# A change to a kernel

A Trainium2 kernel in raw Bass. Each change is traced through the code before it is run; then its result is given, and at the end why.

## The inputs

From the reference program:

~~~python
D_MODEL = 1024
BATCH = 1
SEQ = 512
DEPTH = 2
GRID_W = 64
CTX_LEN = 256
HEAD_DIM = 64
ATT_HEADS = (D_MODEL // 2) // HEAD_DIM
ATT_KV_HEADS = ATT_HEADS // 4
ATT_GROUP = ATT_HEADS // ATT_KV_HEADS
ATT_WIDTH = ATT_HEADS * HEAD_DIM
KV_WIDTH = ATT_KV_HEADS * HEAD_DIM
WINDOW = 128
BLOCK = 128
ROPE_BASE = 10000.0
RWKV_HEADS = (D_MODEL // 2) // HEAD_DIM
RWKV_WIDTH = RWKV_HEADS * HEAD_DIM
DECAY_LORA = 64
ICLR_LORA = 64
GATE_LORA = 128
MLP_HIDDEN = 4 * D_MODEL
N_EVEN = (DEPTH + 1) // 2
N_ODD = DEPTH // 2
NORM_EPS = 1e-6
GN_EPS = 64e-5
ATT_SPLITS = (ATT_WIDTH, KV_WIDTH, KV_WIDTH)
RWKV_SPLITS = (RWKV_WIDTH, RWKV_WIDTH, RWKV_WIDTH, DECAY_LORA, DECAY_LORA, ICLR_LORA, ICLR_LORA, GATE_LORA)
ATT_IN_WIDTH = ATT_WIDTH + 2 * KV_WIDTH
RWKV_IN_WIDTH = 3 * RWKV_WIDTH + 2 * DECAY_LORA + 2 * ICLR_LORA + GATE_LORA
AB_IN_WIDTH = ATT_IN_WIDTH + RWKV_IN_WIDTH
MIX_WIDTH = ATT_WIDTH + RWKV_WIDTH
F32 = jnp.float32
_drawn_inputs = setup_inputs
def setup_inputs(seed: int = 0) -> dict:
    key = jax.random.key(seed)
    ks = jax.random.split(key, 26)
    D = D_MODEL
    def nrm(k, shape, s):
        return jax.random.normal(k, shape, F32) * s
    return {
        'x': nrm(ks[0], (BATCH, SEQ, D), 1.0),
        'c': nrm(ks[1], (BATCH, D), 1.0),
        'ctx': nrm(ks[2], (BATCH, CTX_LEN, D), 1.0),
        'c_ctx': nrm(ks[3], (D,), 1.0),
        'mod_w': nrm(ks[4], (DEPTH, D, 6 * D), 0.5 * D ** -0.5),
        'mod_b': nrm(ks[5], (DEPTH, 6 * D), 0.02),
        'norm_g': 1.0 + nrm(ks[6], (DEPTH, 4, D), 0.02),
        'mlp_w1': nrm(ks[7], (DEPTH, D, MLP_HIDDEN), D ** -0.5),
        'mlp_w2': nrm(ks[8], (DEPTH, MLP_HIDDEN, D), MLP_HIDDEN ** -0.5),
        'ab_w_in': nrm(ks[9], (N_EVEN, D, AB_IN_WIDTH), D ** -0.5),
        'ab_w_out': nrm(ks[10], (N_EVEN, MIX_WIDTH, D), MIX_WIDTH ** -0.5),
        'att_sink': nrm(ks[11], (N_EVEN, ATT_HEADS), 0.5),
        'rwkv_mu': jax.random.uniform(ks[12], (N_EVEN, RWKV_IN_WIDTH), F32, 0.0, 1.0),
        'rwkv_w0': nrm(ks[13], (N_EVEN, 2, RWKV_WIDTH), 0.5),
        'rwkv_w2': nrm(ks[14], (N_EVEN, 2, DECAY_LORA, RWKV_WIDTH), 0.5 * DECAY_LORA ** -0.5),
        'rwkv_a0': nrm(ks[15], (N_EVEN, 2, RWKV_WIDTH), 0.5),
        'rwkv_a2': nrm(ks[16], (N_EVEN, 2, ICLR_LORA, RWKV_WIDTH), 0.5 * ICLR_LORA ** -0.5),
        'rwkv_g2': nrm(ks[17], (N_EVEN, GATE_LORA, RWKV_WIDTH), GATE_LORA ** -0.5),
        'rwkv_kk': 0.85 + nrm(ks[18], (N_EVEN, RWKV_WIDTH), 0.05),
        'rwkv_ka': 1.0 + nrm(ks[19], (N_EVEN, RWKV_WIDTH), 0.05),
        'rwkv_rk': nrm(ks[20], (N_EVEN, RWKV_HEADS, HEAD_DIM), 0.1),
        'rwkv_ln_w': 1.0 + nrm(ks[21], (N_EVEN, RWKV_WIDTH), 0.02),
        'rwkv_ln_b': nrm(ks[22], (N_EVEN, RWKV_WIDTH), 0.02),
        'conv_w_in': nrm(ks[23], (N_ODD, D, 3 * D), D ** -0.5),
        'conv_w': nrm(ks[24], (N_ODD, 3, D), 3.0 ** -0.5),
        'conv_w_out': nrm(ks[25], (N_ODD, D, D), D ** -0.5),
    }
def setup_inputs(seed=0):
    import zlib
    import numpy as np
    out = dict(_drawn_inputs(seed))
    spreads = {}
    factors = {'norm_g': 2.715,
     'att_sink': 64.0,
     'rwkv_w2': 2.894,
     'rwkv_kk': 61.21,
     'rwkv_ka': 2.758,
     'rwkv_ln_w': 38.814,
     'rwkv_ln_b': 34.924}
    for name, (base, spread) in spreads.items():
        noise = np.random.default_rng([zlib.crc32(name.encode()), seed]).standard_normal(out[name].shape)
        drawn = base * np.exp(spread * noise) if base else spread * noise
        out[name] = __import__('jax').numpy.asarray(drawn.astype(out[name].dtype))
    for name, factor in factors.items():
        out[name] = (out[name] * factor).astype(out[name].dtype)
    return out
~~~

## The kernel

This version passes the check below. Parts that the changes do not touch are left out, as marked.

~~~python
_PRM = [("modb0", 48), ("modb1", 48), ("g00", 8), ("g01", 8), ("g02", 8), ("g03", 8), ("g10", 8), ("g11", 8),
        ("g12", 8), ("g13", 8), ("mu", 15), ("w0", 8), ("a0", 8), ("kk", 4), ("ka", 4), ("rk", 4), ("lnw", 4),
        ("lnb", 4), ("cw", 24), ("sink", 8), ("c", 16)]
_CST = [("ident", 128), ("ones", 128), ("onesh", 128), ("scan", 768), ("upper", 64), ("upper_eq", 64), ("lower", 64),
        ("lvl1", 64), ("lvl1t", 64), ("eye64", 64), ("lvl", 5 * 64)]
_CSA = [("rot", 128), ("sel", 512), ("cos", 512), ("sin", 512), ("band_lo", 128), ("band_hi", 128)]
def _columns(table):
    at, out = 0, {}
    for name, n in table:
        out[name] = (at, n)
        at += n
    return out, at
# ... lines 13 to 19 left out
    for kv in range(2):
# ... lines 21 to 39 left out
def build(nc, A):
# ... lines 41 to 45 left out
    MUL, ADD, SUB, MAX, MIN = ALU.mult, ALU.add, ALU.subtract, ALU.max, ALU.min
    P = 128
    T = A["x"].shape[2]
    C = A["ctx"].shape[2]
    KT = A["x"].shape[1]
    N = C + T
# ... lines 52 to 55 left out
    PAIRS = 4
    Q = 64
    G = 2 * N // P
    GD = N // P
# ... lines 60 to 71 left out
    def sb(stack, name, shape, dt=F32):
        return stack.enter_context(nc.sbuf_tensor(own(name), shape, dt))
    def sems(stack, *names):
        return [stack.enter_context(nc.semaphore(own(n))) for n in names]
# ... lines 76 to 91 left out
    small = sb(top, "small", [P, 64])
    psum = [top.enter_context(nc.psum_tensor(f"bank{i}", [P, 1024], F32)) for i in range(4)]
    def bank(i, lo=0, hi=512):
        return psum[i // 2][:, (i % 2) * 512 + lo:(i % 2) * 512 + hi]
    def K(name, lo=0, hi=None):
# ... lines 97 to 101 left out
    def R(name, lo=0, hi=None):
        a, n = prm_at[name]
        return prm[:, a + lo:a + (n if hi is None else hi)]
    raw_loaded = sems(top, "raw_loaded0", "raw_loaded1")
    hi_ready = sems(top, "hi_ready0", "hi_ready1")
    split_ready = sems(top, "split_ready0", "split_ready1")
    mod_used = sems(top, "mod_used0", "mod_used1")
    tile_done = [sems(top, f"tile_done{s}0", f"tile_done{s}1") for s in range(2)]
    tile_free = [sems(top, f"tile_free{s}0", f"tile_free{s}1") for s in range(2)]
# ... lines 111 to 117 left out
            def _(pool):
                for s in stack_sems:
                    pool.sem_clear(s)
    def keep_warm(n, out, width=512):
        for _ in range(n):
            nc.tensor.matmul(out[:, 0:width], K("ones"), cst[:, 0:width], start=True, stop=True)
    def sp_load(sp, n, up=0):
        sp.dma_start(raw[n % 2][:].rearrange("p k m -> p (k m)"), A["w"][n + up]).then_inc(raw_loaded[n % 2], 16)
    def sp_next(sp, n, up=0):
        if is_mod(n):
            sp.wait_ge(mod_used[n % 2], nth(n) + up // 2)
        else:
            sp.wait_ge(split_ready[n % 2], nth(n) + up // 2)
        sp_load(sp, n + 2, up)
    def act_hi(act, n, W, up=0):
# ... lines 133 to 135 left out
        nc.scalar.activation(W[0][n % 2][:], raw[n % 2][:], ACT.Copy).then_inc(hi_ready[n % 2], 1)
# ... lines 137 to 144 left out
    def pe_block(pe, n, W, H, up=0, tiles=2, parts=((0, None),), ready=None, start_k=0):
        s = n % 2
        pe.wait_ge(split_ready[s], nth(n) + up // 2)
        for m in range(tiles):
            if nth(n) > 1:
                pe.wait_ge(tile_free[s][m], nth(n) - 1 + up // 2)
            for k in range(KT):
                if ready is not None and m == 0:
                    pe.wait_ge(*ready(k))
                for w, h in ((0, 0), (0, 1), (1, 0)):
                    for b, (lo, hi) in parts:
                        last = nc.tensor.matmul(bank(b(s, m), 0, hi - lo), W[w][s][:, k, m * P:(m + 1) * P],
                                                H[h][:, k, lo:hi], start=(k == 0 and w == h == 0),
# ... lines 158 to 162 left out
    mix = ExitStack()
    qT, rT = yb[:, 0:PAIRS, :], yb[:, PAIRS:KT, :]
    attT = qT
    kT = sb(mix, "kT", [P, PAIRS, N])
    vT = sb(mix, "vT", [P, PAIRS, N])
# ... lines 168 to 173 stand in the diff
    proj = ExitStack()
    hT = [sb(proj, f"h{i}", [P, KT, N], F32R) for i in range(2)]
    W = [[sb(proj, f"w{i}{s}", [P, KT, 256], F32R) for s in range(2)] for i in range(2)]
    both = ((lambda s, m: 2 * (2 * s + m), (C, N)), (lambda s, m: 2 * (2 * s + m) + 1, (0, C)))
    with ExitStack() as st:
        ctxT = kkT[:].rearrange("p a n -> p (a n)")[:, 0:KT * C].rearrange("p (k c) -> p k c", c=C)
# ... lines 180 to 182 left out
        S = sems(st, "const_in", "x_in", "csig", "cs_ready", "eps_ready", "mod_ready", "sq_ready", "sq_used",
# ... lines 184 to 189 left out
        with nc.Block() as block:
            @block.sync
            def _(sp):
                sp.dma_start(prm[:], A["prm"]).then_inc(const_in, 16)
                sp_load(sp, 0)
                sp_load(sp, 1)
                with sp.Fori(0, S_IN // 2) as turn:
                    n = 2 * turn
                    for s in range(2):
                        sp_next(sp, s, n)
                sp_next(sp, S_IN)
            @block.scalar
            def _(act):
                act.dma_start(x[:], A["x"]).then_inc(x_in, 16)
                act.dma_start(ctxT, A["ctx"]).then_inc(x_in, 16)
                act.dma_start(cst[:], A["cst"]).then_inc(x_in, 16)
# ... lines 206 to 239 left out
            def _(pe):
                def modulation(n):
                    pe.wait_ge(raw_loaded[n % 2], 16 * (n // 2 + 1))
                    at = (n % 2) * 256
# ... lines 244 to 267 left out
            def _(dve):
                link = Chain(dve, dve_chain)
                nc.vector.memset(small[:, 0:1], EPS)
                nc.vector.memset(small[:, 1:2], GN_EPS).then_inc(eps_ready, 1)
# ... lines 272 to 291 left out
                for k in range(0, KT, 2):
# ... lines 293 to 296 left out
                    for c, lo, hi in streams:
                        i = nc.vector.scalar_tensor_tensor(hT[1][:, k, lo:hi], hf[k % 4][:, lo:hi],
                                                           mod0[:, k, c:c + 1], hT[0][:, k, lo:hi].bitcast(F32), ADD,
# ... lines 300 to 302 left out
            def _(pool):
                for k in range(1, KT, 2):
                    if k == 5:
                        pool_lo(pool, S_IN, W)
                    pool.wait_ge(hhi_ready, k + 1)
                    nc.gpsimd.tensor_tensor(hT[1][:, k], hf[k % 4], hT[0][:, k].bitcast(F32), SUB)\
                        .then_inc(h_odd, 1)
# ... lines 310 to 319 stand in the diff
        NB = S_MOD - S_IN
        def acc(n, m, lo, hi):
            t = psum[2 * (n % 2) + m]
            return t[:, 512 + lo:512 + hi] if lo < C else t[:, lo - C:hi - C]
# ... lines 324 to 335 stand in the diff
                with pe.Fori(0, (NB - 3) // 2) as turn:
                    up = 2 * turn
                    for j in range(2):
                        pe_block(pe, S_IN + 2 + j, W, hT, up=up, parts=both)
                pe_block(pe, S_MOD - 1, W, hT, tiles=1, parts=both[:1])
                pe.sem_inc(tile_done[(S_MOD - 1) % 2][1], 1)
            @block.gpsimd
            def _(pool):
                with pool.Fori(0, (NB - 3) // 2) as turn:
                    up = 2 * turn
                    for j in range(2):
                        pool_lo(pool, S_IN + 2 + j, W, up)
                pool_lo(pool, S_MOD - 1, W)
            @block.scalar
            def _(act):
                for n in range(S_IN, S_MOD):
                    for m in range(2):
# ... lines 353 to 357 left out
                        d, first = dest[t]
# ... lines 359 to 362 left out
                        else:
                            j = t - 6
                            if j == 0:
                                act.wait_ge(mus_ready, 1)
                            if j >= 2:
                                act.wait_ge(pad_used, j - 1)
# ... lines 369 to 371 left out
                            i.then_inc(pad_ready, 1)
# ... lines 373 to 378 left out
                act.wait_ge(mixed, 15)
# ... lines 380 to 382 left out
            def _(dve):
                link = Chain(dve, dve_chain)
                for i in range(2):
                    nc.vector.memset(pad[i][:], 0.0)
                nc.vector.tensor_scalar(mus[:, 1, :], R("mu"), 0.5, None, MUL)
                link(nc.vector.tensor_scalar(mus[:, 0, :], R("mu"), -1.0, 1.0, MUL, ADD))
                dve.sem_inc(mus_ready, 1)
                for j in range(15):
                    n, m = S_IN + (j + 6) // 2, j % 2
# ... lines 392 to 412 stand in the diff
            @block.tensor
            def _(pe):
                for g in range(GD):
                    last = nc.tensor.transpose(psum[3][:, g * P:(g + 1) * P], kvT[:, 1, g * P:(g + 1) * P], K("ident"))
                last.then_inc(vt_done, 1)
                for p in range(PAIRS):
                    pe.wait_ge(ksq_ready, p + 1)
                    if p >= 2:
                        pe.wait_ge(knorm_used, p - 1)
                    for lo, hi in ((0, 512), (512, N)):
                        last = nc.tensor.matmul(psum[1 + p % 2][:, lo:hi], K("onesh"), sq[p % 2][:, lo:hi],
                                                start=True, stop=True)
                    last.then_inc(knorm_sum, 1)
            @block.scalar
            def _(act):
                for p in range(PAIRS):
                    act.wait_ge(knorm_sum, p + 1)
                    nc.scalar.activation(nrm[:, p, :], psum[1 + p % 2][:, 0:N], ACT.Sqrt).then_inc(knorm_used, 1)
                act.wait_ge(vt_done, 1)
                nc.scalar.activation(vtok[:].rearrange("p g c -> p (g c)"), psum[3][:, 0:N], ACT.Copy)
            @block.vector
            def _(dve):
                link = Chain(dve, dve_chain)
                for p in range(PAIRS):
                    if p >= 2:
                        dve.wait_ge(knorm_sum, p - 1)
                    nc.vector.tensor_scalar(kkT[:, p, :], kT[:, p, :], R("kk", p, p + 1), None, MUL)
                    link(nc.vector.tensor_scalar(sq[p % 2][:], kT[:, p, :], R("kk", p, p + 1), None, MUL))
# ... lines 441 to 449 stand in the diff
        kd = sb(st, "kd", [P, N])
        vS = sb(st, "vS", [P, GD, HD])
        qs = [sb(st, f"qs{i}", [P, T]) for i in range(2)]
        tmp = [sb(st, f"rot{i}", [P, T]) for i in range(2)]
        pr = [sb(st, f"prob{i}", [P, 5 * P]) for i in range(2)]
        pt = [sb(st, f"probT{i}", [P, 5 * P]) for i in range(2)]
        oS = sb(st, "oS", [P, 2, NQ, P])
# ... lines 457 to 467 stand in the diff
            return (2 + len(keys(units[u][1]))) * P
        def transposed_at(u, c):
# ... lines 470 to 472 left out
        with nc.Fori(0, 2) as kv:
            with clear_then_block(S) as block:
                @block.scalar
                def _(act):
                    nc.scalar.activation(selS[:].rearrange("p a c -> p (a c)"),
                                         csa[:, bass.ds(csa_at["sel"][0] + kv * 256, 256)], ACT.Copy)\
                        .then_inc(sel_ready, 1)
                    nc.scalar.activation(vS[:], vtok[:, :, bass.ds(kv * HD, HD)], ACT.Copy).then_inc(vs_ready, 1)
                    act.wait_ge(kd_done, 1)
                    nc.scalar.activation(kd[:, 0:C], psum[0][:, 0:C], ACT.Copy).then_inc(sel_ready, 1)
                    def exponentials(u):
                        i, b, h = units[u]
                        e = u % 4
                        act.wait_ge(max_ready, u + 1)
                        if u >= 2:
                            act.wait_ge(pt_done, u - 1)
                        if u >= 4:
                            act.wait_ge(o_ready, u - 3)
                        nc.scalar.activation(pr[u % 2][:, 0:width(u)], psum[u % 2][:, 0:width(u)], ACT.Exp,
                                             bias=nmx[:, e:e + 1], scale=HD ** -0.5,
                                             accum_out=rs[:, e:e + 1]).then_inc(exp_ready, 1)
                        nc.scalar.activation(es[:, e:e + 1], sinks[:, 0, 2 * i + h:2 * i + h + 1], ACT.Exp,
                                             bias=nmx[:, e:e + 1], scale=1.0).then_inc(exp_ready, 1)
                    def transposed(u):
                        act.wait_ge(pt_done, u + 1)
                        if u >= 2:
                            act.wait_ge(o_done, u - 1)
                        n = width(u) // P
                        i = nc.scalar.activation(pt[u % 2][:, 0:min(n, 4) * P], bank(4 + u % 2, 0, min(n, 4) * P),
                                                 ACT.Copy)
                        if n == 5:
                            i = nc.scalar.activation(pt[u % 2][:, 4 * P:5 * P], transposed_at(u, 4), ACT.Copy)
                        i.then_inc(pt_ready, 1)
                    for u in range(NU + 1):
                        if u < NU:
# ... lines 508 to 513 stand in the diff
                    for lo, hi in ((0, C), (C, 512), (512, N)):
                        nc.tensor.matmul(psum[0][:, lo:hi], selS[:, 0, :], kvT[:, 0, lo:hi], start=True, stop=True)
                    for a, lo, hi in ((0, C, 512), (256, 512, N)):
                        last = nc.tensor.matmul(psum[1][:, a:a + hi - lo], selS[:, 1, :], kvT[:, 0, lo:hi],
                                                start=True, stop=True)
                    last.then_inc(kd_done, 1)
                    for i in range(2):
                        last = nc.tensor.matmul(bank(4 + i), KA("rot"), qT[:, 2 * kv + i, :], start=True,
# ... lines 522 to 524 left out
                    def scores(u):
# ... lines 526 to 533 left out
                        at = C + js[0] * P
# ... lines 535 to 540 left out
                    def products(u):
                        i, b, h = units[u]
                        n = width(u) // P
                        pe.wait_ge(pt_ready, u + 1)
# ... lines 545 to 548 left out
                        last.then_inc(o_done, 1)
# ... lines 550 to 555 left out
                    for u in range(NU):
                        if u in (1, 2):
                            keep_warm(2, bank(7))
                        pe.wait_ge(exp_ready, 2 * u + 1)
                        n = width(u) // P
                        if u >= 2:
                            pe.wait_ge(pt_ready, u - 1)
# ... lines 563 to 565 left out
                        if n == 4:
                            last.then_inc(pt_done, 1)
                        if u + 2 < NU:
                            scores(u + 2)
                        if u >= 2:
                            pe.wait_ge(o_ready, u - 1)
                        if n == 5:
                            nc.tensor.transpose(transposed_at(u, 4), pr[u % 2][:, 4 * P:5 * P], K("ident"))\
                                .then_inc(pt_done, 1)
# ... lines 575 to 577 left out
                    for i in range(2):
                        pe.wait_ge(o_ready, NU)
                        for b in range(NQ):
                            last = nc.tensor.transpose(bank(i, b * P, (b + 1) * P), oS[:, i, b, :], K("ident"))
                        last.then_inc(ot_done, 1)
                @block.vector
                def _(dve):
# ... lines 585 to 602 left out
                    def maximum(u):
# ... lines 604 to 615 left out
                        nc.vector.tensor_scalar(nmx[:, e:e + 1], mx[:, e:e + 1], -(HD ** -0.5),
                                                sinks[:, 1, 2 * i + h:2 * i + h + 1], MUL, MIN)\
                            .then_inc(max_ready, 1)
                    def denominator(u):
                        e = u % 4
                        dve.wait_ge(exp_ready, 2 * u + 2)
                        link(nc.vector.tensor_tensor(den[:, e:e + 1], rs[:, e:e + 1], es[:, e:e + 1], ADD))
                        link(nc.vector.reciprocal(den[:, e:e + 1], den[:, e:e + 1]))
                    def output(u):
                        i, b, h = units[u]
                        e = u % 4
                        dve.wait_ge(o_done, u + 1)
                        nc.vector.tensor_scalar(oS[:, i, b, h * HD:(h + 1) * HD], out_at(u), den[:, e:e + 1], None,
                                                MUL).then_inc(o_ready, 1)
# ... lines 630 to 635 stand in the diff
                        if u >= 1:
                            output(u - 1)
                    output(NU - 1)
                    for i in range(2):
                        dve.wait_ge(ot_done, i + 1)
                        nc.vector.tensor_copy(attT[:, 2 * kv + i, :], bank(i))
    att_in.close()
# ... lines 643 to 648 stand in the diff
    lws = sb(drw, "lws", [P, 2, P])
    vs = sb(drw, "vs", [P, 2, N])
    AR = sb(drw, "AR", [P, G, 2, P])
# ... lines 652 to 658 left out
    with nc.Fori(0, PAIRS) as p:
        with ExitStack() as st:
# ... lines 661 to 663 left out
            kkS, rS = sb(st, "kkS", [P, N]), sb(st, "rS", [P, T])
            S = sems(st, "lw_in", "lora_done", "sig_ready", "cum_ready", "exc_ready", "exp_ready", "kp_ready",
                     "bb_ready", "vs_ready", "bsum_in", "bsum_done", "dve_chain")
# ... lines 667 to 678 stand in the diff
                            for lo, hi in ((0, 512), (512, N)):
                                last = nc.tensor.matmul(psum[2 * kind + d][:, lo:hi], lws[r, kind, :],
                                                        lora[r, kind, lo:hi], start=True, stop=True)
                            last.then_inc(lora_done, 1)
                    pe.wait_ge(exp_ready, 1)
                    pe.wait_ge(sig_ready, 4)
                    keep_warm(4, bank(7))
                    pe.wait_ge(bsum_in, 1)
                    nc.tensor.matmul(bank(0), K("onesh"), bb[:, 0, 0:T], start=True, stop=True).then_inc(bsum_done, 1)
# ... lines 688 to 693 stand in the diff
                            nc.scalar.activation(dst[:, d, :], psum[2 * kind + d][:, 0:N], ACT.Sigmoid,
                                                 bias=prm[:, bass.ds(prm_at[bias][0] + 4 * d + p, 1)])\
                                .then_inc(sig_ready, 1)
                    nc.scalar.activation(vs[:, 0, :], vT[:, p, :], ACT.Copy)
                    nc.scalar.activation(kkS[:], kkT[:, p, :], ACT.Copy)
                    nc.scalar.activation(rS[:], rT[:, p, :], ACT.Copy).then_inc(vs_ready, 1)
                    act.wait_ge(vs_ready, 1)
                    nc.scalar.activation(vs[:, 1, 0:C], vs[:, 0, 0:C][:, ::-1], ACT.Copy)
                    nc.scalar.activation(vs[:, 1, C:N], vs[:, 0, C:N][:, ::-1], ACT.Copy).then_inc(vs_ready, 1)
                    act.wait_ge(cum_ready, 1)
                    nc.scalar.activation(Pn[:], cum[:], ACT.Exp, scale=DECAY).then_inc(exp_ready, 1)
                    nc.scalar.activation(Pp[:], cum[:], ACT.Exp, scale=-DECAY).then_inc(exp_ready, 1)
                    act.wait_ge(exc_ready, 1)
                    nc.scalar.activation(Pv[:], sg[:], ACT.Exp, scale=-DECAY).then_inc(exp_ready, 1)
                @block.gpsimd
                def _(pool):
                    pool.wait_ge(sig_ready, 4)
                    for d in range(2):
                        i = nc.gpsimd.tensor_tensor(bb[:, d, :], kkT[:, p, :], al[:, d, :], MUL)
                    i.then_inc(bb_ready, 1)
                    pool.wait_ge(cum_ready, 1)
                    nc.gpsimd.tensor_tensor(sg[:], cum[:], sg[:], SUB).then_inc(exc_ready, 1)
                @block.vector
                def _(dve):
# ... lines 718 to 733 left out
                    dve.wait_ge(exp_ready, 1)
# ... lines 735 to 737 left out
                    dve.wait_ge(exp_ready, 2)
# ... lines 739 to 749 left out
                    dve.wait_ge(exp_ready, 3)
# ... lines 751 to 757 left out
        with ExitStack() as st:
# ... lines 759 to 764 left out
            S = sems(st, "t_done", "t_ready", "pk_done", "lt_done", "l_done", "rb_done", "pk_used", "lt_used",
# ... lines 766 to 773 left out
            NBT = 3
# ... lines 775 to 795 left out
            with clear_then_block(S) as block:
                @block.sync
                def _(sp):
                    with sp.Fori(0, TURNS) as t:
                        for s in range(2):
                            n = S_MOD + s
                            sp.wait_ge(mod_used[n % 2], TURNS * p + t + nth(n))
                            sp_load(sp, n + 2, 2 * TURNS * p + 2 * t)
                @block.tensor
                def _(pe):
                    def transposes(src, b, out):
                        for g in range(4 * b, 4 * b + 4):
                            at = (g - 4 * b) * P
# ... lines 809 to 817 left out
                    for b in range(NBT):
# ... lines 819 to 831 left out
                        for g, h, c in units(b):
                            at = 512 * h + (g - 4 * b) * P
# ... lines 834 to 840 left out
                        for g, c, h in by_rows(b):
                            t0, at = (g % GD) * P + c * Q, (2 * (g - 4 * b) + c) * Q
# ... lines 843 to 846 left out
                        for g, c, h in by_rows(b):
                            t0, at = (g % GD) * P + c * Q, (2 * (g - 4 * b) + c) * Q
# ... lines 849 to 851 left out
                        for g, c, h in by_rows(b):
                            if is_lat(g):
                                t0, at = (g % GD) * P + c * Q, (g - 4 * b) * Q
# ... lines 855 to 861 left out
                    pe.wait_ge(pk_used, NBT)
                    keep_warm(4, bank(6))
                    first_transposes(NBT - 1)
                    def next_x(lv, b):
                        pe.wait_ge(xt_ready, NBT * lv + b + 1)
                        transposes(XT, b, bank(2 * b + 1)).then_inc(tr_done, 1)
                    for lv in range(LVL):
                        for b in range(NBT):
                            if lv:
                                pe.wait_ge(x_ready, NBT * (lv - 1) + b + 1)
                            else:
                                pe.wait_ge(*((l_used, NBT), (rb_used, NBT), (xt0_ready, NBT))[b])
                                if b:
                                    keep_warm(2, bank(2 * b))
                            for g, c, h in by_rows(b):
                                n, at = 2 * g + c, (g - 4 * b) * Q
# ... lines 878 to 882 left out
                        for b in range(NBT):
                            pe.wait_ge(w_ready, NBT * lv + b + 1)
# ... lines 885 to 895 left out
                    def by_chunk(n, b):
                        at = (n // 2 - 4 * b) * Q
                        return chunk_bank(b, n % 2)[:, at:at + Q]
                    for b in range(NBT):
                        pe.wait_ge(xt_ready, NBT * (LVL - 1) + b + 1)
                        if b == 2:
                            pe.wait_ge(me_ready, 1)
                        keep_warm(1, bank(2 * b), 256)
                        for g, h, c in units(b):
                            k = 2 * g + h
# ... lines 906 to 911 stand in the diff
                                                    att_[half(c), g, h * Q:(h + 1) * Q], XT[half(c), k, :],
                                                    start=True, stop=True)
                        last.then_inc(me_done, 1)
                    for b in range(NBT):
                        pe.wait_ge(me_ready, b + 1)
                        keep_warm(1, bank(2 * b), 256)
                        for g, h, c in units(b):
                            k = 2 * g + h
                            nc.tensor.matmul(bank(2 * b, (k - 8 * b) * Q, (k - 8 * b + 1) * Q)[half(c)],
                                             XT[half(c), k, :], F[half(c), k, :], start=True, stop=True)
                        if b == 0:
# ... lines 923 to 934 stand in the diff
                            n, at = ND * d + s, (s - C // Q) * Q
                            for h in range(2):
                                nc.tensor.matmul(bank(2 + d, at, at + Q)[half(h)], Z[half(h), d, s, :],
                                                 AR[half(h), n // 2, 1, half(n % 2)], start=True, stop=True)
                    def own_out(s):
                        for d in range(2):
                            n = ND * d + s
                            g, c = n // 2, n % 2
                            at = (4 * d + (s - C // Q) // 2) * Q
# ... lines 944 to 950 left out
                    for s in range(ND):
                        pe.wait_ge(z_ready, s + 1)
                        for d in range(2):
                            n = ND * d + s
                            for h in range(2):
                                at = (2 * (s % 2) + d) * Q
# ... lines 957 to 962 stand in the diff
                        for d in range(2):
                            n = ND * d + s
                            g, c = n // 2, n % 2
                            for h in range(2):
                                last = nc.tensor.matmul(bank(s % 2, d * Q, (d + 1) * Q)[half(h)],
# ... lines 968 to 973 stand in the diff
                    for s in range(2):
                        pe.wait_ge(mod_used[s], TURNS * p + (S_IN // 2 + TURNS))
                    pe.wait_ge(z_ready, ND + 1)
                    for t in range(TURNS):
                        for s in range(2):
                            for m in range(2):
                                at = 4 * t + 2 * s + m
                                last = nc.tensor.matmul(bank(0, at, at + 1),
# ... lines 982 to 985 left out
                def _(act):
                    def first_xt(b):
                        act.wait_ge(x0t_done, b + 1)
                        nc.scalar.activation(XT[:, 8 * b:8 * b + 8, :], cols(5, b), ACT.Copy).then_inc(xt0_ready, 1)
# ... lines 990 to 998 left out
                    for lv in range(LVL - 1):
                        for b in range(NBT):
                            act.wait_ge(tr_done, NBT * lv + b + 1)
# ... lines 1002 to 1011 left out
                def _(pool):
                    pool.wait_ge(pk_done, NBT)
# ... lines 1014 to 1028 left out
                def _(dve):
# ... lines 1030 to 1056 left out
                    for lv in range(LVL):
                        for b in range(NBT):
                            dve.wait_ge(w_done, NBT * lv + b + 1)
# ... lines 1060 to 1063 left out
                        for b in range(NBT):
# ... lines 1065 to 1067 left out
                            dve.wait_ge(xx_done, NBT * lv + b + 1)
                            nc.vector.tensor_tensor(XT[:, k, :], XT[:, k, :], cols(2 * b, b), ADD)\
                                .then_inc(xt_ready, 1)
                    for b in range(NBT):
# ... lines 1072 to 1079 left out
                        i.then_inc(fg_ready, 1)
                    dve.wait_ge(fg_ready, NBT)
# ... lines 1082 to 1121 left out
    with ExitStack() as st:
# ... lines 1123 to 1125 left out
        S = sems(st, "g2_in", "mean_done", "yc_ready", "gsq_ready", "var_done", "root_ready", "yn_ready", "ys_ready",
# ... lines 1127 to 1129 left out
        with clear_then_block(S) as block:
            @block.sync
            def _(sp):
                sp.dma_start(g2[:], A["g2"]).then_inc(g2_in, 16)
                for j in range(2):
                    sp_next(sp, S_OUT + j)
            @block.tensor
            def _(pe):
                for i in range(PAIRS):
                    nc.tensor.matmul(bank(i), K("onesh"), rT[:, i, :], start=True, stop=True).then_inc(mean_done, 1)
                pe.wait_ge(g2_in, 16)
                for i in range(PAIRS):
                    nc.tensor.matmul(bank(4 + i), g2[:, i * P:(i + 1) * P], gT[:], start=True, stop=True)\
                        .then_inc(gate_done, 1)
                for i in range(PAIRS):
                    pe.wait_ge(gsq_ready, i + 1)
                    nc.tensor.matmul(bank(i), K("onesh"), sq[i % 2][:], start=True, stop=True).then_inc(var_done, 1)
                pe.wait_ge(root_ready, PAIRS)
                pe_block(pe, S_OUT, W, h, parts=one,
                         ready=lambda k: (lo_made, max(1, k - PAIRS + 2)))
            @block.scalar
            def _(act):
# ... lines 1152 to 1158 left out
                nc.scalar.activation(h[0][:, 0:PAIRS, :], attT, ACT.Copy).then_inc(hi_made, 1)
# ... lines 1160 to 1169 left out
                for i in range(PAIRS):
                    act.wait_ge(o_ready, i + 1)
                    nc.scalar.activation(h[0][:, PAIRS + i, :], rT[:, i, :], ACT.Copy).then_inc(hi_made, 1)
            @block.vector
            def _(dve):
# ... lines 1175 to 1183 left out
                for i in range(PAIRS):
# ... lines 1185 to 1187 left out
                    nc.vector.tensor_tensor(rT[:, i, :], bank(4 + i), rT[:, i, :], MUL).then_inc(o_ready, 1)
            @block.gpsimd
            def _(pool):
                for j in range(2):
                    pool_lo(pool, S_OUT + j, W)
                pool.wait_ge(hi_made, 1)
                nc.gpsimd.tensor_tensor(h[1][:, 0:PAIRS, :], attT, h[0][:, 0:PAIRS, :].bitcast(F32), SUB)\
                    .then_inc(lo_made, 1)
                for i in range(PAIRS):
                    pool.wait_ge(hi_made, i + 2)
                    nc.gpsimd.tensor_tensor(h[1][:, PAIRS + i, :], rT[:, i, :], h[0][:, PAIRS + i, :].bitcast(F32),
                                            SUB).then_inc(lo_made, 1)
# ... lines 1200 to 1202 left out
            def _(sp):
                with sp.Fori(0, nb // 2 - 1) as turn:
                    up = 2 * turn
                    for j in range(2):
                        sp_next(sp, n0 + 2 + j, up)
            @block.gpsimd
            def _(pool):
                with pool.Fori(0, nb // 2 - 1) as turn:
                    up = 2 * turn
                    for j in range(2):
                        pool_lo(pool, n0 + 2 + j, W, up)
            @block.tensor
            def _(pe):
                pe_block(pe, n0 + 1, W, h, parts=one)
                with pe.Fori(0, nb // 2 - 1) as turn:
                    up = 2 * turn
                    for j in range(2):
                        pe_block(pe, n0 + 2 + j, W, h, up=up, parts=one)
            @block.scalar
            def _(act):
                for j in range(nb):
                    n = n0 + j
                    for m in range(2):
                        act.wait_ge(tile_done[n % 2][m], nth(n))
                        if m == 1 and j + 2 < nb:
                            act_hi(act, n + 2, W)
                        nc.scalar.activation(evac(2 * j + m), bank(2 * (n % 2) + m), ACT.Copy)\
                            .then_inc(tile_free[n % 2][m], 1)
    def norms(layer, g_post, gate_tile, g_pre=None, pre_layer=None, pre_tile=None, n0=None):
        with ExitStack() as st:
# ... lines 1233 to 1235 left out
            S = sems(st, "sq_ready", "sq_used", "root_ready", "t_ready", "x_even", "x_odd", "hf_ready", "hs_ready",
# ... lines 1237 to 1244 left out
            with clear_then_block(S) as block:
                if rounds == 2:
                    @block.sync
                    def _(sp):
                        for j in range(2):
                            sp_next(sp, n0 + j)
                @block.scalar
                def _(act):
# ... lines 1253 to 1263 left out
                    if rounds == 1:
                        for k in range(KT):
                            act.wait_ge(x_ready[k % 2], k // 2 + 1)
                            act.dma_start(A["out"][:, k, :], x[:, k, :]).then_inc(out_done, 16)
# ... lines 1268 to 1280 left out
                def _(pe):
                    for i in range(rounds * KT):
                        if i == KT:
                            keep_warm(6, bank(5))
                        pe.wait_ge(sq_ready, i + 1)
                        nc.tensor.matmul(bank(6 + i // KT), K("ones"), sq[i % 2][:], start=i % KT == 0,
                                         stop=i % KT == KT - 1).then_inc(sq_used, 1)
                    if rounds == 2:
                        keep_warm(5, bank(5))
                        pe_block(pe, n0, W, h, parts=one, ready=lambda k: (h_ready[k % 2], k // 2 + 1))
# ... lines 1291 to 1329 left out
                def _(pool):
                    if rounds == 2:
                        for j in range(2):
                            pool_lo(pool, n0 + j, W)
                    for k in range(1, KT, 2):
                        pool.wait_ge(t_ready, k + 1)
                        nc.gpsimd.tensor_tensor(x[:, k, :], x[:, k, :], yb[:, k, :], ADD).then_inc(x_odd, 1)
                    if rounds == 2:
                        for k in range(1, KT, 2):
                            pool.wait_ge(hhi_ready, k + 1)
                            nc.gpsimd.tensor_tensor(h[1][:, k], hf[k % 4][:], h[0][:, k].bitcast(F32), SUB)\
                                .then_inc(h_odd, 1)
    def mlp(n0, last_phase):
        with ExitStack() as st:
# ... lines 1344 to 1346 left out
            S = sems(st, "sq_ready", "hid_hi", "hid_ready")
            sq_ready, hid_hi, hid_ready = S
            NB = 32
            with clear_then_block(S) as block:
                @block.sync
                def _(sp):
                    with sp.Fori(0, NB // 2 - 1 - last_phase) as turn:
                        up = 2 * turn
                        for j in range(2):
                            sp_next(sp, n0 + 2 + j, up)
                @block.gpsimd
                def _(pool):
                    with pool.Fori(0, NB // 2 - 1) as turn:
                        up = 2 * turn
                        for j in range(2):
                            pool_lo(pool, n0 + 2 + j, W, up)
                @block.tensor
                def _(pe):
                    def quarter(n, first, up, hidden):
                        for j in range(first, 8):
                            pe_block(pe, n + j, W, h if j < 4 else hid, up=up, parts=one,
                                     ready=(lambda k: (hid_ready, hidden + k + 1)) if j == 4 else None)
                    quarter(n0, 1, 0, 0)
                    with pe.Fori(0, NB // 8 - 1) as turn:
                        up = 8 * turn
                        quarter(n0 + 8, 0, up, up + 8)
                @block.scalar
                def _(act):
                    def quarter(up, ahead):
                        for j in range(8):
                            n = n0 + j
                            if j < 4:
                                for m in range(2):
# ... lines 1380 to 1386 left out
                                    nc.scalar.activation(hid[0][:, t], sq[t % 2][:], ACT.Copy).then_inc(hid_hi, 1)
# ... lines 1388 to 1429 left out
    with ExitStack() as st:
# ... lines 1431 to 1433 left out
        S = sems(st, "u_ready", "c1_ready", "cv_ready", "chi_ready", "cv_used", "dve_chain")
        u_ready, c1_ready, cv_ready, chi_ready, cv_used, dve_chain = S
        dense(S_CIN, 12, lambda t: gates[:, t, :] if t < 2 * KT else u[:, t - 2 * KT, 1:T + 1], W, h)
        with clear_then_block(S) as block:
            @block.sync
            def _(sp):
                for j in range(2):
                    sp_next(sp, S_COUT + j)
            @block.tensor
            def _(pe):
                pe_block(pe, S_COUT, W, h, parts=one, ready=lambda k: (cv_used, k + 1))
            @block.vector
            def _(dve):
                link = Chain(dve, dve_chain)
                dve_hi(dve, S_COUT, W)
                nc.vector.memset(u[:, :, 0], 0.0)
                link(nc.vector.memset(u[:, :, T + 1], 0.0))
                for k in range(KT):
                    link(nc.vector.tensor_tensor(u[:, k, 1:T + 1], u[:, k, 1:T + 1], gates[:, KT + k, :], MUL))
                    dve.sem_inc(u_ready, 1)
                    dve.wait_ge(c1_ready, k + 1)
                    c = cv[k % 4]
                    for tap, o in ((0, 0), (2, 2)):
                        link(nc.vector.scalar_tensor_tensor(c[:], u[:, k, o:o + T],
                                                            R("cw", tap * KT + k, tap * KT + k + 1), c[:], MUL, ADD))
                    nc.vector.tensor_tensor(c[:], c[:], gates[:, k, :], MUL).then_inc(cv_ready, 1)
            @block.scalar
            def _(act):
                for k in range(KT):
                    if k == 1:
                        act_hi(act, S_COUT + 1, W)
                    act.wait_ge(u_ready, k + 1)
                    if k >= 4:
                        act.wait_ge(cv_used, k - 3)
                    nc.scalar.activation(cv[k % 4][:], u[:, k, 1:T + 1], ACT.Copy,
                                         scale=R("cw", KT + k, KT + k + 1)).then_inc(c1_ready, 1)
                    act.wait_ge(cv_ready, k + 1)
                    nc.scalar.activation(h[0][:, k], cv[k % 4][:], ACT.Copy).then_inc(chi_ready, 1)
            @block.gpsimd
            def _(pool):
                pool_lo(pool, S_COUT, W)
                for k in range(KT):
                    if k == KT // 2:
                        pool_lo(pool, S_COUT + 1, W)
                    pool.wait_ge(chi_ready, k + 1)
                    nc.gpsimd.tensor_tensor(h[1][:, k], cv[k % 4][:], h[0][:, k].bitcast(F32), SUB)\
                        .then_inc(cv_used, 1)
# ... lines 1481 to 1486 left out
def kernel(**inputs):
# ... lines 1488 to 1492 left out
    T, C, D = v["x"].shape[1], v["ctx"].shape[1], v["x"].shape[2]
# ... lines 1494 to 1522 left out
    at, n = _columns(_PRM)
    prm = np.concatenate([parts[name].reshape(128, -1) for name, _ in _PRM], axis=1)
    assert prm.shape == (128, n)
    lw = np.stack([v["rwkv_w2"][0], v["rwkv_a2"][0]], 0).reshape(2, 128, 4, 128).transpose(2, 1, 0, 3)
# ... lines 1527 to 1533 left out
    A = {k: nc.dram_tensor(k + "_in", a.shape, mybir.dt.from_np(a.dtype), kind="ExternalInput").ap()
         for k, a in arrays.items()}
    A["out"] = nc.dram_tensor("out_T", (128, KT, T), mybir.dt.float32, kind="ExternalOutput").ap()
# ... lines 1537 to 1540 left out
~~~

## The check

Each version is built for the chip and then run in the instruction-level simulator with its race detector on. The run must end, and the outputs must be finite and agree with the reference within bounds. A version can fail by a data race, a semaphore race, a deadlock, NaN or inf, wrong values, a read of memory that it has not written, or a refusal by the build. The simulator fills memory that was never written with NaN and refuses most reads of bytes that still belong to an earlier tile. The race detector takes semaphore waits and drains, with what follows from them, as order. Queue order serves between TensorE's matmuls and transposes, except in the row-tile case below; on another engine it does not order a compute instruction's write after an earlier compute instruction's read, whatever the distance. It also counts as data races, when nothing orders them, two engines on one PSUM bank and 32-partition quadrant, reads included; two matmuls from different row tiles of one tiling mode into one bank and quadrant; and two Pool instructions in which different Q7 cores both read or both write the same 16 partitions, the cores being counted from each operand's start partition. A wait on an engine's compute instruction covers its earlier compute instructions. Most reads of SBUF or PSUM bytes last written under another tensor's name are refused, padding included.

## Change 1, to the kernel above

~~~diff
--- before.py
+++ after.py
@@ -168,6 +168,7 @@
     lora = sb(mix, "lora", [P, 2, N])
     gT = sb(mix, "gT", [P, T])
     kkT = sb(mix, "kkT", [P, PAIRS, N])
+    lw = sb(mix, "lw", [P, PAIRS, 2, P])
     att_in = ExitStack()
     csa = sb(att_in, "csa", [P, NCSA])
     kvT = sb(att_in, "kvT", [P, 2, N])
@@ -310,10 +311,10 @@
                 pool_lo(pool, S_IN + 1, W)
     with ExitStack() as st:
         pad = [sb(st, f"pad{i}", [P, N + 4]) for i in range(2)]
-        nb = [sb(st, f"nb{i}", [P, N + 2]) for i in range(2)]
-        mus = sb(st, "mus", [P, 2, 15])
-        S = sems(st, "csa_in", "mus_ready", "pad_ready", "pad_used", "base_ready", "mixed", "dve_chain")
-        csa_in, mus_ready, pad_ready, pad_used, base_ready, mixed, dve_chain = S
+        nb = sb(st, "nb", [P, N + 2])
+        mus = small[:, 2:32].rearrange("p (a j) -> p a j", a=2)
+        S = sems(st, "later_in", "mus_ready", "pad_ready", "pad_used", "base_ready", "mixed", "dve_chain")
+        later_in, mus_ready, pad_ready, pad_used, base_ready, mixed, dve_chain = S
         dest = [(qT[:, i, :], C) for i in range(4)] + [(kvT[:, i, :], 0) for i in range(2)] \
             + [(rT[:, i, :], C) for i in range(4)] + [(kT[:, i, :], 0) for i in range(4)] \
             + [(vT[:, i, :], 0) for i in range(4)] + [(lora[:, i, :], 0) for i in range(2)] + [(gT[:], C)]
@@ -324,12 +325,14 @@
         with clear_then_block(S) as block:
             @block.sync
             def _(sp):
-                sp.dma_start(csa[:], A["csa"]).then_inc(csa_in, 16)
+                sp.dma_start(csa[:], A["csa"]).then_inc(later_in, 16)
+                for i in range(PAIRS):
+                    sp.dma_start(lw[:, i], A["lw"][i]).then_inc(later_in, 16)
                 with sp.Fori(0, (NB - 1) // 2) as turn:
                     up = 2 * turn
                     for j in range(2):
                         sp_next(sp, S_IN + 1 + j, up)
-                sp.wait_ge(csa_in, 16)
+                sp.wait_ge(later_in, 16 * (PAIRS + 1))
             @block.tensor
             def _(pe):
                 pe_block(pe, S_IN + 1, W, hT, parts=both[:1])
@@ -392,21 +395,23 @@
                     d, first = dest[j + 6]
                     segs = ((0, C), (C, N))[first > 0:]
                     dve.wait_ge(pad_ready, j + 1)
+                    if j:
+                        dve.wait_ge(mixed, j)
                     a = segs[0][0] + (2 if first else 0)
-                    link(nc.vector.tensor_tensor(nb[j % 2][:, a:N + 2], pad[j % 2][:, a:N + 2],
+                    link(nc.vector.tensor_tensor(nb[:, a:N + 2], pad[j % 2][:, a:N + 2],
                                                  pad[j % 2][:, a + 2:N + 4], ADD))
                     dve.sem_inc(pad_used, 1)
                     dve.wait_ge(tile_free[n % 2][m], nth(n))
                     for lo, hi in segs:
                         o = 2 * (lo > 0)
-                        i = nc.vector.scalar_tensor_tensor(d[:, lo - first:hi - first], nb[j % 2][:, o + lo:o + hi],
+                        i = nc.vector.scalar_tensor_tensor(d[:, lo - first:hi - first], nb[:, o + lo:o + hi],
                                                            mus[:, 1, j:j + 1], d[:, lo - first:hi - first], MUL, ADD)
                     i.then_inc(mixed, 1)
     proj.close()
     vtok = sb(att_in, "vtok", [P, GD, P])
+    nrm = sb(att_in, "knorm", [P, PAIRS, N])
     with ExitStack() as st:
         sq = [sb(st, f"ksq{i}", [P, N]) for i in range(2)]
-        nrm = sb(st, "knorm", [P, PAIRS, N])
         S = sems(st, "ksq_ready", "knorm_sum", "knorm_used", "knorm_ready", "vt_done", "dve_chain")
         ksq_ready, knorm_sum, knorm_used, knorm_ready, vt_done, dve_chain = S
         with clear_then_block(S) as block:
@@ -441,9 +446,7 @@
                     nc.vector.tensor_tensor(sq[p % 2][:], sq[p % 2][:], sq[p % 2][:], MUL).then_inc(ksq_ready, 1)
                 for p in range(PAIRS):
                     dve.wait_ge(knorm_used, p + 1)
-                    link(nc.vector.tensor_scalar(nrm[:, p, :], nrm[:, p, :], 1e-12, None, MAX))
-                    link(nc.vector.reciprocal(nrm[:, p, :], nrm[:, p, :]))
-                    link(nc.vector.tensor_tensor(kkT[:, p, :], kkT[:, p, :], nrm[:, p, :], MUL))
+                    nc.vector.tensor_scalar(nrm[:, p, :], nrm[:, p, :], 1e-12, None, MAX)
     NQ = T // P
     with ExitStack() as st:
         selS = sb(st, "selS", [P, 2, P])
@@ -457,11 +460,14 @@
         mx, nmx, rs, es, den = (sb(st, n, [P, 4]) for n in ("mx", "nmx", "rs", "es", "den"))
         sinks = sb(st, "sinks", [P, 2, 4])
         S = sems(st, "sel_ready", "kd_done", "q_done", "kd_ready", "q_ready", "vs_ready", "s_done", "banded",
-                 "max_ready", "exp_ready", "pt_done", "pt_ready", "o_done", "o_ready", "ot_done", "dve_chain")
+                 "max_ready", "exp_ready", "pt_done", "pt_ready", "o_done", "o_ready", "ot_done", "inv_ready",
+             "dve_chain")
         (sel_ready, kd_done, q_done, kd_ready, q_ready, vs_ready, s_done, banded, max_ready, exp_ready, pt_done,
-         pt_ready, o_done, o_ready, ot_done, dve_chain) = S
+         pt_ready, o_done, o_ready, ot_done, inv_ready, dve_chain) = S
         units = [(i, b, h) for i in range(2) for b in range(NQ) for h in range(2)]
         NU = len(units)
+        SLICE = PAIRS * N // (2 * NU)
+        nrm_flat, kk_flat = (t[:].rearrange("p a n -> p (a n)") for t in (nrm, kkT))
         def keys(b):
             return [j for j in (b - 1, b, b + 1) if 0 <= j < NQ]
         def width(u):
@@ -508,6 +514,12 @@
                             exponentials(u)
                         if u >= 1:
                             transposed(u - 1)
+                @block.gpsimd
+                def _(pool):
+                    for u in range(NU):
+                        pool.wait_ge(inv_ready, u + 1)
+                        at = bass.ds(kv * (NU * SLICE) + u * SLICE, SLICE)
+                        nc.gpsimd.tensor_tensor(kk_flat[:, at], kk_flat[:, at], nrm_flat[:, at], MUL)
                 @block.tensor
                 def _(pe):
                     pe.wait_ge(sel_ready, 1)
@@ -630,6 +642,8 @@
                     maximum(0)
                     maximum(1)
                     for u in range(NU):
+                        s = nrm_flat[:, bass.ds(kv * (NU * SLICE) + u * SLICE, SLICE)]
+                        nc.vector.reciprocal(s, s).then_inc(inv_ready, 1)
                         denominator(u)
                         if u + 2 < NU:
                             maximum(u + 2)
@@ -643,6 +657,8 @@
     NCH = 2 * N // Q
     ND = N // Q
     TURNS = (S_OUT - S_MOD) // PAIRS // 2
+    SEQ0 = 2
+    SEQ1, SEQ2 = 256, 256
     WARM = 192
     LVL = 5
     drw = ExitStack()
@@ -667,12 +683,9 @@
             (lw_in, lora_done, sig_ready, cum_ready, exc_ready, exp_ready, kp_ready, bb_ready, vs_ready, bsum_in,
              bsum_done, dve_chain) = S
             with clear_then_block(S) as block:
-                @block.sync
-                def _(sp):
-                    sp.dma_start(lws[:], A["lw"][p]).then_inc(lw_in, 16)
                 @block.tensor
                 def _(pe):
-                    pe.wait_ge(lw_in, 16)
+                    pe.wait_ge(lw_in, 1)
                     for kind in range(2):
                         for d in range(2):
                             r = slice(d * HD, (d + 1) * HD)
@@ -688,6 +701,7 @@
                     keep_warm(1, bank(7))
                 @block.scalar
                 def _(act):
+                    nc.scalar.activation(lws[:], lw[:, p], ACT.Copy).then_inc(lw_in, 1)
                     for kind, (dst, bias) in enumerate(((sg, "w0"), (al, "a0"))):
                         for d in range(2):
                             act.wait_ge(lora_done, 2 * kind + d + 1)
@@ -906,6 +920,7 @@
                             nc.tensor.matmul(bank(2 * b, (k - 8 * b) * Q, (k - 8 * b + 1) * Q)[half(c)],
                                              MT[half(c), k, :], vtt[half(c), g, h * Q:(h + 1) * Q], start=True,
                                              stop=True)
+                        keep_warm(1, bank(2 * b + 1), WARM)
                         for g, h, c in units(b):
                             k, n = 2 * g + h, 2 * g + c
                             last = nc.tensor.matmul(by_chunk(n, b)[half(h)],
@@ -923,12 +938,15 @@
                             pe.wait_ge(me_ready, NBT)
                         if b == 2:
                             pe.wait_ge(fg_ready, 1)
+                        keep_warm(1, bank(2 * b + 1), WARM)
                         for g, h, c in units(b):
                             n = 2 * g + c
                             last = nc.tensor.matmul(by_chunk(n, b)[half(h)],
                                                     ktt[half(c), g, h * Q:(h + 1) * Q],
                                                     vtt[half(c), g, h * Q:(h + 1) * Q], start=True, stop=True)
                         last.then_inc(fg_done, 1)
+                    pe.wait_ge(fg_ready, NBT - 1)
+                    keep_warm(SEQ0, bank(2))
                     pe.wait_ge(fg_ready, NBT)
                     def state_out(s):
                         for d in range(2):
@@ -957,6 +975,8 @@
                                 last = nc.tensor.matmul(bank(6 + h, at, at + Q)[half(n % 2)], E[half(h), n, :],
                                                         Z[half(h), d, s, :], start=True, stop=True)
                         last.then_inc(u_done, 1)
+                        if SEQ1:
+                            keep_warm(1, bank((s + 1) % 2), SEQ1)
                         if s >= C // Q:
                             state_out(s)
                         pe.wait_ge(u_ready, s + 1)
@@ -968,6 +988,8 @@
                                                         btt[half(c), g, h * Q:(h + 1) * Q], U[half(c), 2 * g + h, :],
                                                         start=True, stop=True)
                         last.then_inc(zp_done, 1)
+                        if SEQ2:
+                            keep_warm(1, bank((s + 1) % 2), SEQ2)
                         if s >= C // Q:
                             last = own_out(s)
                     last.then_inc(y_done, 1)
~~~

### Trace

1. Hunks in order.
- `lw` [P, 4, 2, 128] is added to `mix`.
- `nb` becomes one buffer, `mus` moves into `small[:, 2:32]`, and `csa_in` is renamed `later_in`.
- The sync queue loads four `lw` pieces and waits for 16 * 5.
- The mixing loop gains `dve.wait_ge(mixed, j)`.
- `nrm` moves to `att_in`. Its reciprocal and the `kkT` product leave the norm block for the attention block, with new `inv_ready`, `SLICE` and a Pool stream.
- `lws` is filled by ScalarE instead of a DMA, and `lw_in` now counts 1.
- `keep_warm` calls are added on banks 2b+1 (twice), on bank 2, and on banks 0/1 inside the scan over `s`.

2. Space in the mixing block, in bytes per partition.
- Top: `x`, `yb` and `raw` give 3 * 16384 = 49152. `cst` has 1856 columns (7424), `prm` has 259 (1036), and `small` takes 256. Sum 57868.
- `mix`: `kT`, `vT` and `kkT` give 36864, `lora` 6144, `gT` 2048, `lw` 4096. Sum 49152.
- `att_in`: `csa` 7680, `kvT` 6144. Sum 13824.
- `proj`: `hT` 49152, `W` 32768. Sum 81920.
- Local: `pad` 6176, `nb` 3080.
- The total is 212020, against about 208 KiB = 212992 usable by the Trainium skill's SBUF page. The old total was 211124 plus top-level tiles that are not printed.
- What remains, under a kilobyte, must hold those hidden tiles and padding. Modulation results would take several hundred bytes. The sum is near the limit but not shown to exceed it.
- The first block also carries `lw`. Its local tiles are partly unprinted, and `ctxT` there is a view of `kkT`. Nothing printed shows an overflow.

3. Does `small[:, 2:32]` collide? The printed writers are columns 0 and 1 only (`EPS`, `GN_EPS`). The view is 30 columns split as 2 by 15, which matches `mus[:, 1, j:j + 1]` for j up to 14. Both halves are written on VectorE, then `link` and `sem_inc(mus_ready, 1)`. ScalarE waits for `mus_ready` at j = 0. Any other use of columns 2 to 31 would be in omitted lines; none is printed.

4. Single `nb`.
- At j = 0 there is no wait, and it is the first write.
- At j = 1, `wait_ge(mixed, 1)` holds the write until iteration 0's last `scalar_tensor_tensor` has completed. With two segments only the last one increments, and a wait on it covers the earlier one.
- At j = 14 the wait is for 14, with 14 increments made.
- No cycle appears: `mixed` for j-1 comes from earlier work on the same queue.
- The range read is `nb[:, o + lo:o + hi]`. For `first` = C, `a` = C + 2 and the read starts at C + 2. For `first` = 0, `a` = 0. All of it is written.

5. `later_in`: five DMAs add 80, and `wait_ge(later_in, 16 * (PAIRS + 1))` is 80, the full total. The DMA page warns that intermediate counts prove nothing; only the full sum is awaited here. `A["lw"]` is transposed `(2, 1, 0, 3)` to (4, 128, 2, 128), so piece i matches `lw[:, i]`, [128, 2, 128].

6. Norm block. `tensor_scalar(... 1e-12, None, MAX)` runs after `knorm_used` reaches p + 1, so ScalarE has written the pair. The four writes touch separate bytes, and nothing later in this block reads them. `kkT` holds the unnormalised product when the block ends, and the next reader is in a later block. `nrm` is allocated after `proj.close()` and lives until `att_in.close()`, so it keeps its name and bytes.

7. Attention slices. NU = 2 * 4 * 2 = 16, and SLICE = 4 * 768 / 32 = 96.
- With kv = 0, u = 0 the slice is 0:96. With u = 15 it is 1440:1536.
- With kv = 1, u = 0 it starts at 1536, and the last ends at 3072.
- Every column is inverted exactly once, with no double reciprocal.
- VectorE increments `inv_ready` on each reciprocal. Pool waits for u + 1 and then multiplies that slice. VectorE's next reciprocal touches the next 96 columns, so it cannot overwrite what Pool reads.
- `kkT` is touched by no other printed engine in this block.
- Both Pool operands and the output are SBUF tiles from partition 0, so each Q7 core keeps to its own 16 partitions.
- `inv_ready` is in `S`, which is cleared for each kv. The tuple order matches the name list: `ot_done`, `inv_ready`, `dve_chain`.
- Pool's final product is closed by the block end, before `kkS` and `bb` read `kkT`.

8. `lws`. ScalarE copies `lw[:, p]` first and increments `lw_in`; PE waits for 1. Both sides are [128, 2, 128]. ScalarE then waits for `lora_done`, which PE gives after its matmuls, so there is no circular wait. A rewrite at p + 1 falls in a later block. The removed sync body contained only this load. A leftover wait for 16 in VectorE's omitted lines cannot be seen.

9. `keep_warm(1, bank(2 * b + 1), WARM)`.
- `chunk_bank` is omitted. `by_chunk(n, b)[half(h)]` contracts over `half(c)`, so the two row tiles need different banks. The waits for `me_ready` 1 at b = 2 and `me_ready` NBT at b = 0 fit a scheme of bank 2b+1 for one parity and a shared bank 6/7 for the other.
- First site: `xt_ready` of the last level has been awaited before the warm write to bank 2b+1. The warm write precedes the chunk outputs, which start afresh.
- Second site: `me_ready` NBT has been awaited at b = 0, so the first results in banks 1, 3 and 5 have been consumed. The chunk matmuls follow and use `start=True`.
- The warm matmul is a full-array one, not another row tile of the half mode, so PE order is enough.

10. `pe.wait_ge(fg_ready, NBT - 1)` then `keep_warm(SEQ0, bank(2))`. Bank 2 is the F output of b = 1. `fg_ready` = 2 comes after VectorE's work for b = 0 and 1. VectorE may still read b = 2's banks 4, 5 and a shared one, not bank 2. `state_out` later rewrites bank 2.

11. Scan over `s`: may the warm write hit a live product?
- s = 0: SEQ1 writes bank 1 after `fg_ready` 3 and `z_ready` 1. The product goes to bank 0, and SEQ2 writes bank 1 again.
- s = 1: `z_ready` 2 is awaited first, meaning that the product in bank 0 has been folded into Z. Only then does SEQ1 write bank 0. The product goes to bank 1 and SEQ2 writes bank 0.
- s = 5 has the same parity: bank 0, last filled at s = 4, is consumed by `z_ready` 6.
- s = 11: bank 0 is free after `z_ready` 12, and bank 1 holds the product until `z_ready` 13.
- At no step does PE write the bank VectorE is reading.
- `zp_done` is attached before SEQ2, and `last` then comes from `own_out`, so `y_done` sits on the right instruction.

12. Weighing: no printed line yields a race, a stall or a wrong value. The riskiest new access is the warm write to bank (s+1)%2, closed by `pe.wait_ge(z_ready, s + 1)`. What remains is unseen: space within a kilobyte, other columns of `small`, and `chunk_bank`. The forecast is a pass, with a space refusal as the chief alternative.

Verdict before the run: it passes the check (chance of passing: 80 in 100).

### Result

The version passed the check.

## Why change 1 passed

A near version failed with a data race:

~~~text
RaceCondition: Single-core race (core 0)
WRITE(nb) without proper synchronization with prior op READ(nb) which is DVE instruction #37, but this WRITE is only synchronized with DVE instructions through #36.
Prior Instruction I-959 : DVE TensorScalarPtr wait:S[tile_free10]>=2 out=[dt.float32@yb_set+2048:[[4096, 128], [1, 512]]] in=[dt.float32@nb_set+258:[[770, 128], [1, 512]], dt.float32@small_set+17:[[64, 128], [1, 1]], dt.float32@yb_set+2048:[[4096, 128], [1, 512]]] op0=AluOpType.mult reverse0=False op1=AluOpType.add reverse1=False apply_transpose=False is_tensor_scalar_addr=False is_scalar_tensor_tensor=True is_tensor_tensor_scan=False negate_second_output=False  update:S[mixed]++1
[cut]
~~~

From that version to this one:

~~~diff
--- before.py
+++ after.py
@@ -396,4 +396,6 @@
                     segs = ((0, C), (C, N))[first > 0:]
                     dve.wait_ge(pad_ready, j + 1)
+                    if j:
+                        dve.wait_ge(mixed, j)
                     a = segs[0][0] + (2 if first else 0)
                     link(nc.vector.tensor_tensor(nb[:, a:N + 2], pad[j % 2][:, a:N + 2],
~~~

The easiest place to break was the single `nb` buffer. In iteration j the `scalar_tensor_tensor` reads `nb[:, o + lo:o + hi]`, and iteration j + 1 then rewrites `nb[:, a:N + 2]`, both on VectorE. The two buffers `nb[j % 2]` used to put another iteration between a read and the rewrite of its bytes. `link` orders the add before its readers, but does not cover the last reader before the next add.

The added `if j:` / `dve.wait_ge(mixed, j)` covers it. The last `scalar_tensor_tensor` of each iteration gives one `mixed`, so at j = 1 the wait asks for the completion of iteration 0's read. Every awaited increment comes from earlier work on the same queue, so nothing is circular.

The near version lacks only those two lines. Its message names WRITE(nb) against READ(nb) in I-959, DVE instruction #37, with order only through #36. The operand `small_set+17` is `mus[:, 1, 0:1]`, so the read is iteration 0's; `nb_set+258` is C + 2, and the instruction carries `update:S[mixed]++1`. The writer is likely iteration 1's add, since the message does not print it. The deciding rule is the stated check: queue order outside TensorE does not order a compute instruction's write after an earlier compute instruction's read.

On a chip. No chip run of this version is shown, and a pass in the simulator leaves that open.

The trace in hindsight. The forecast was right. Step 4 decided it: it found the wait for `mixed` at j = 1 and at j = 14, and saw that no cycle arises. The totals 212020 and 211124, the slice of 96 and the `later_in` total of 80 all recount. The pass settles the open doubts for the build and simulator: the unprinted space beside the printed total, other uses of `small`, and a leftover wait for 16 on `lw_in`. Step 9 rested on a guess at the left-out `chunk_bank`, and step 10 partly on unprinted VectorE reads.

To carry over. When a double buffer on VectorE is cut to one, check that a wait that covers the last reader of the previous trip, or an explicit drain, comes before the next write, since a chain from writer to reader does not order the reader before the next writer.
